# A change to a kernel

A Trainium2 kernel in raw Bass. Each change is traced through the code before it is run; then its result is given, and at the end why.

## The inputs

From the reference program:

~~~python
D_MODEL = 1024
BATCH = 1
SEQ = 512
DEPTH = 1
PLE_DIM = 256
M_HEADS = 4
M_HEAD_DIM = 128
M_WIDTH = M_HEADS * M_HEAD_DIM
M_CHUNK = 64
A_HEADS = 8
A_KV_GROUPS = 2
A_HEAD_DIM = 64
A_WIDTH = A_HEADS * A_HEAD_DIM
KV_WIDTH = A_KV_GROUPS * A_HEAD_DIM
CMP_BLOCK = 32
CMP_STRIDE = 16
CMP_HIDDEN = 128
SEL_BLOCK = 64
N_SELECT = 16
WINDOW = 512
A_Q_BLOCK = 32
ALIBI_MAX = 8.0
MIX_WIDTH = M_WIDTH + A_WIDTH
IN_WIDTH = 4 * M_WIDTH + 2 * M_HEADS + A_WIDTH + 6 * KV_WIDTH + 3 * A_HEADS
D_FF = 2048
CONV_WIDTH = 3
EPS = 1e-6
NEG = -1e30
BIG = 1e30
DEPTH_2 = 2
GRID_W = 64
N_META = 16
HEAD_DIM = 64
ATTN_HEADS = 8
ATTN_KV_HEADS = 2
ATTN_GROUP = ATTN_HEADS // ATTN_KV_HEADS
ATTN_WIDTH = ATTN_HEADS * HEAD_DIM
ATTN_KV_WIDTH = ATTN_KV_HEADS * HEAD_DIM
NA_HEADS = 8
NA_WIDTH = NA_HEADS * HEAD_DIM
NA_KH_MAX = 8
NA_KW = 16
Q_BLOCK = 128
ROPE_THETA = 10000.0
IN_COLS = ATTN_WIDTH * 2 + ATTN_KV_WIDTH * 2 + NA_WIDTH * 4 + D_MODEL * 2
_drawn_inputs = setup_inputs
def setup_inputs(seed=0):
    out = dict(first_inputs(seed))
    for name, value in second_inputs(seed + 1).items():
        if name != "x":
            out[name + "_2"] = value
    return out
def setup_inputs(seed=0):
    import zlib
    import numpy as np
    out = dict(_drawn_inputs(seed))
    spreads = {}
    factors = {'mlstm_norm_g': 3.014,
     'cmp_pos_k': 8.0,
     'cmp_pos_v': 8.0,
     'conv_b': 6.287,
     'ple_norm_g': 7.346,
     'norm_g_2': 6.982,
     'q_norm_g_2': 8.0,
     'k_norm_g_2': 8.0,
     'na_rpb_2': 8.0}
    for name, (base, spread) in spreads.items():
        noise = np.random.default_rng([zlib.crc32(name.encode()), seed]).standard_normal(out[name].shape)
        drawn = base * np.exp(spread * noise) if base else spread * noise
        out[name] = __import__('jax').numpy.asarray(drawn.astype(out[name].dtype))
    for name, factor in factors.items():
        out[name] = (out[name] * factor).astype(out[name].dtype)
    return out
~~~

## The kernel

This version passes the check below. Parts that the changes do not touch are left out, as marked.

~~~python
import math
from contextlib import ExitStack
import concourse.bass as bass
import numpy as np
from concourse import mybir
F32, F32R, BF16 = mybir.dt.float32, mybir.dt.float32r, mybir.dt.bfloat16
ALU, ACT, AX = mybir.AluOpType, mybir.ActivationFunctionType, mybir.AxisListType
P = 128
S, D = 512, 1024
KT, TT = D // P, S // P
EPS, NEG = 1e-6, -1e30
PLE, FF = 256, 2048
MH, MD = 4, 128
AH, AG, AD = 8, 2, 64
NH = 8
CB, CS, CH = 32, 16, 128
NC = (S - CB) // CS + 1
MW, AW, KW = MH * MD, AH * AD, AG * AD
Z_MQ, Z_MK, Z_MV, Z_MO = 0, MW, 2 * MW, 3 * MW
Z_MI = 4 * MW
Z_AQ = Z_MI + 2 * MH
Z_KC = Z_AQ + AW
Z_VC, Z_KS, Z_VS, Z_KX, Z_VX = (Z_KC + i * KW for i in range(1, 6))
Z_AG = Z_KC + 6 * KW
FOUR_ROWS = 4 * 4 * S
META = 16
T2 = S + META
HALF = T2 // 2
ROW = 576
GW, ROWS = 64, S // 64
NAW = 16
QB = P // ROWS
C_QA, C_KA, C_VA, C_ZA = 0, 512, 640, 768
# ... lines 34 to 39 stand in the diff
    dist = (S - P) + q[:, None] - np.arange(S)[None, :]
    out["ndist"] = np.where(dist >= 0, -dist, NEG)
    head = (q[:, None] // AD) * (AH // AG) + np.arange(AH // AG)[None, :]
    out["qscale"] = AD ** -0.5 * 2.0 ** (head + 1.0)
    out["later"] = np.where(q[None, :] >= q[:, None], 0.0, NEG)
    t = (np.arange(TT)[None, :] * P + q[:, None])[:, :, None, None]
    end = np.arange(32)[None, None, None, :] * CS + CB - 1
    slope = (2.0 ** -(np.arange(AH) + 1.0))[None, None, :, None]
    ok = (end <= t) & (np.arange(32) < NC)
    out["cbias"] = np.where(ok, -slope * (t - end), NEG) + 0 * slope
    out["cvalid"] = (ok + 0 * end)[:, :, 0, :]
    out["hsel"] = (q[:, None] // AD == np.arange(2)[None, :])
    blk = q[:, None] // META
    out["own_pair"] = (blk % 2 * 4 + blk // 2 == np.arange(AH)[None, :])
    out["own_head"] = (blk == np.arange(AH)[None, :])
    out["spread"] = ((q[:, None] % 64 == q[None, :] % META) & (q[:, None] % 64 < META))
    inv = (np.float32(10000.0) ** (-np.arange(0, 32, 2, dtype=np.float32) / np.float32(32))).astype(np.float32)
    n = np.arange(S)
    row = np.concatenate([n % ROWS, np.zeros(META, int)]).astype(np.float32)
    col = np.concatenate([n // ROWS, np.zeros(META, int)]).astype(np.float32)
    ang = np.concatenate([row[None] * inv[:, None]] * 2 + [col[None] * inv[:, None]] * 2)
    out["cos"] = np.tile(np.cos(ang), (2, 1))
    out["sin"] = np.tile(np.sin(ang), (2, 1)) * np.where(q[:, None] % 32 < 16, -1.0, 1.0)
    cc, jj = (q // ROWS)[:, None], (np.arange(2 * P) // ROWS)[None, :]
    for name, b in (("na_first", 0), ("na_inner", 1), ("na_last", GW // QB - 1)):
        c, j = QB * b + cc, QB * b - 8 + jj
        start = np.clip(c - NAW // 2, 0, GW - NAW)
        out[name] = np.where((j >= start) & (j < start + NAW), 0.0, NEG)
    sel = np.zeros((P, MH, P))
    for h in range(MH):
        sel[h, h] = 1.0
    out["pick"] = sel
    return {k: np.asarray(v, np.float32).reshape(P, -1) for k, v in out.items()}
PARAMS = [("ln1", 8), ("ln2", 8), ("ple", 8), ("fin1", 8), ("conv_w", 48), ("conv_b", 16), ("mnorm", 4),
          ("pe_k", 32), ("pe_v", 32), ("gate_b", 2), ("norm_a", 8), ("norm_b", 8), ("fin2", 8),
          ("qg_a", 1), ("qg_b", 1), ("kg_a", 1), ("kg_b", 1)]
def offsets(pairs):
    at, out = 0, {}
    for name, n in pairs:
        out[name] = (at, n)
        at += n
    return out, at
class Tally:
    def step(self, *operands, **options):
        return self
    matmul = transpose = activation = dma_start = then_inc = wait_ge = memset = step
    tensor_tensor = tensor_scalar = scalar_tensor_tensor = tensor_copy = reciprocal = step
    stream_shuffle = reduce_max = reduce_sum = tensor_tensor_scan = tensor_tensor_reduce = step
# ... lines 88 to 93 left out
    def wait_ge(self, sem, value):
        if self.passed.get(sem.name, 0) < value:
            self.e.wait_ge(sem, value)
            self.passed[sem.name] = value
# ... lines 98 to 113 left out
    def at(self, *event):
        return self.sem, self.value[event] if self.counted else self.value.get(event, self.step)
# ... lines 116 to 120 left out
    def at(self, *event):
        for s in self.signals:
            if s.has(*event):
                return s.at(*event)
        assert not self.signals[0].counted, event
        return self.signals[0].at(*event)
# ... lines 127 to 141 left out
def program(nc, A):
    ctx = ExitStack()
    with ctx:
        def semaphore(name):
            return ctx.enter_context(nc.semaphore(name))
        PE, AC, DV, PO, SP = queues = [Queue(e, n) for e, n in (
            (nc.tensor, "pe"), (nc.scalar, "act"), (nc.vector, "dve"), (nc.gpsimd, "pool"), (nc.sync, "sp"))]
# ... lines 149 to 168 left out
        def place(name, shape, dt, at):
            t = nc.alloc_sbuf_tensor_at(name, shape, dt, offset=at)
            n = 2 if dt == BF16 else 4
            return t, at + n * math.prod(shape[1:]) + (-n * math.prod(shape[1:])) % 64
# ... lines 173 to 191 left out
        ident, ones = fixed("identity", [P, P]), fixed("ones", [P, P])
# ... lines 193 to 207 left out
        bank = ctx.enter_context(nc.psum_tensor("bank", [P, 8, 512], F32))
        x_rows, _ = place("x_rows", [P, TT, D], F32, g_at)
        c = R
        mqT, c = place("mq", [P, MH, S], F32, c)
        mkT, c = place("mk", [P, MH, S], F32, c)
        mv, c = place("mv", [P, TT, MH, MD + 1], F32, c)
        mo, c = place("mo_gate", [P, TT, MW], F32, c)
        g4, c = place("gate_rows", [MH, 5, S], F32, c)
        ag_rows, _ = place("branch_gate_rows", [P, S], F32, c)
        negM, c = place("neg_M", [P, S], F32, c)
        decay, c = place("decay", [P, 2, S], F32, c)
        WT, c = place("mlstm_weights", [P, 2, TT, S], F32, c)
        assert c <= R_END, c
        row_1, pieces_1 = WT[:, :, TT - 1, 0:S // 2], [WT[:, i, TT - 1, 0:S // 2] for i in range(2)]
        gr = {n: g4[:, i, :] for i, n in enumerate(("f", "a", "b", "i", "m"))}
        c = g_at
        aqT, c = place("aq", [P, 4, S], F32, c)
        kvT, c = place("kv", [P, 4, S], F32, c)
        vs, c = place("vs", [P, 2, TT, KW], F32, c)
        ag, c = place("ag", [P, TT, 3 * AH], F32, c)
        col4, c = place("gate_columns", [P, 3, TT, MH], F32, c)
        msq, c = place("m_square", [P, 2, TT, MH], F32, c)
        late, c = place("later", [P, P], F32, c)
        pick, c = place("pick", [P, MH, P], F32, c)
        den, c = place("mlstm_den", [P, 4], F32, c)
        diag0, c = place("diag0", [P, 2, P], F32, c)
        msq_of, c = place("square_scratch", [P, P], F32, c)
        ndist, c = place("distance", [P, S], F32, c)
        cb, c = place("cmp_bias", [P, TT, AH * 32], F32, c)
        cv, c = place("cmp_valid", [P, TT, 32], F32, c)
        cw2, c = place("cmp_w2", [P, 2, 2 * AD], F32, c)
        assert c <= g_end, c - g_at
        vT, _ = place("v_features", [P, S], F32, work_at)
        c = work_at
        block, c = place("cmp_blocks", [P, CB // 2, 2 * NC], F32, c)
        hid, c = place("cmp_hidden", [P, 4, 32], F32, c)
        assert c <= R
        nsa_at = R + 3 * FOUR_ROWS + 4 * TT * MH * (MD + 1)
        a_sum, c = place("a_features", [P, 4, S], F32, R)
        sc_s, pr_s, pt_s = ([[None] * 2 for _ in range(2)] for _ in range(3))
        pr_at, pt_at, sc_at = c, R + 2 * FOUR_ROWS, work_at
        for n in range(2):
            for g in range(2):
                pr_s[n][g], pr_at = place(f"probs{n}_{g}", [P, S], F32, pr_at)
                pt_s[n][g], pt_at = place(f"probsT{n}_{g}", [P, TT, P], F32, pt_at)
                sc_s[n][g], sc_at = place(f"scores{n}_{g}", [P, S], F32, sc_at)
        assert pr_at <= R + 2 * FOUR_ROWS and pt_at <= nsa_at - FOUR_ROWS and sc_at <= R
        nstat, c = place("softmax_stats", [P, 6, 3, AH], F32, nsa_at)
        part, c = place("branch_part", [P, 512], F32, c)
        m_rows = [None, None]
        for n in range(2):
# ... lines 259 to 265 stand in the diff
        masks, after_masks = place("na_masks", [P, 3, 2 * P], F32, c)
        mask_at = R_END - 3 * 2 * 2 * P - 2 * P
        mask_at -= mask_at % 64
        maskb, c = place("na_mask16", [P, 3, 2 * P], BF16, mask_at)
        idb, _ = place("ident16", [P, P], BF16, c)
        c = R
        NB = 3
        conv, acc_, th = [None] * NB, [None] * NB, [None] * NB
        for n in range(NB):
            conv[n], c = place(f"conv_in{n}", [P, S + 2], F32, c)
            acc_[n], c = place(f"conv_out{n}", [P, S], F32, c)
            th[n], c = place(f"conv_tanh{n}", [P, S], F32, c)
        gate, c = place("ple_gate", [P, 4, S], F32, c)
        row_2, c = place("norm_row", [P, S], F32, c)
        assert c <= nsa_at
        A_hi, c = place("a_hi", [P, 4, S], F32R, after_masks)
        A_lo, c = place("a_lo", [P, 4, S], F32R, c)
        assert wide_end <= after_masks
        for n in range(2):
            n_factor[n], c = place(f"branch_factor{n}", [P, 4, P], F32, c)
        assert c <= R_END, (c, R_END)
        pp, c = place("p_projected", [P, KT, S], F32, after_masks)
        gain_sq = [None, None]
        for n in range(2):
            gain_sq[n], c = place(f"gained_squares{n}", [P, S], F32, c)
        assert c <= mask_at
        acc_g = tmp
        class Layer:
            pass
        layers, g_at_of = [], (h_at, g_at)
        for l in range(2):
            y, L = Layer(), "ab"[l]
            layers.append(y)
            y.L, y.last, y.n_out = L, l == 1, S if l == 1 else T2
            y.oa_hi, c = place(f"oa_hi_{L}", [P, 4, ROW], F32R, g_at if y.last else h_at)
            y.oa_lo, c = place(f"oa_lo_{L}", [P, 4, ROW], F32R, c)
            ob_at = c
            y.ob_hi, c = place(f"ob_hi_{L}", [P, 4, ROW], F32R, c)
            y.ob_lo, c = place(f"ob_lo_{L}", [P, 4, ROW], F32R, c)
            y.vb, c = place(f"vb_{L}", [P, 5, NH * AD], F32, ob_at)
            npt2_at = c
            y.cos, near_wide_at = place(f"cos_{L}", [P, T2], F32, c)
            y.sin, c = place(f"sin_{L}", [P, T2], F32, near_wide_at)
            y.v_own, c = place(f"v_own_{L}", [P, NH * AD], F32, c)
            assert c <= (g_end if y.last else g_at)
            y.q_hi, y.q_lo = [place(f"q_{n}_{L}", [P, 4, ROW], F32R, g_at_of[l] + 16 * ROW * i)[0]
                              for i, n in enumerate(("hi", "lo"))]
            y.qT, c = place(f"q_{L}", [P, 4, T2], F32, R)
            y.kT, c = place(f"k_{L}", [P, T2], F32, c)
# ... lines 315 to 348 left out
            wide, wide_end = place(f"inverse_{L}", [P, NH * AD], F32, gpt_end)
            near_wide, _ = place(f"near_inverse_{L}", [P, NH * AD], F32, near_wide_at)
            y.wide = {"g": wide, "n": near_wide}
# ... lines 352 to 429 left out
        product = signal(PE, "product")
# ... lines 431 to 724 left out
        def dv_diag(name, pieces, root=1):
            n = TT // len(pieces)
            for i, piece in enumerate(pieces):
                ins = DV.e.tensor_tensor(piece.rearrange("p (t q) -> p t q", t=n), ident[:, :].unsqueeze(1).broadcast_to([P, n, P]),
                                         var[:, root, n * i:n * i + n].unsqueeze(2).broadcast_to([P, n, P]), ALU.mult)
# ... lines 730 to 751 left out
        def sp_x_in():
            sp_table("ident", ident[:, :], ident_in)
# ... lines 754 to 798 left out
        def pe_x_in():
            for f in range(2):
                for t in range(TT):
                    b = TT * f + t
                    PE.wait_ge(*ident_in.at("ident"))
                    PE.wait_ge(*x_in[t][f].at())
                    for k in range(4):
                        ins = PE.e.transpose(bank[:, b, k * P:(k + 1) * P],
                                             x_rows[:, t, (4 * f + k) * P:(4 * f + k + 1) * P], ident[:, :])
# ... lines 808 to 868 left out
        def pe_gates():
# ... lines 870 to 883 left out
            for t in range(TT):
                ins = PE.e.transpose(bank[:, b, 32 * t:32 * t + 32], ag_rows[64:96, t * P:(t + 1) * P], ident[64:96, 64:96])
            ins.then_inc(*gates_turned())
        def pe_rows():
            PE.wait_ge(*row_step.at("f"))
            b = pe_bank(dense_1, "rows turned")
            for n, name in enumerate(("i", "m")):
                for t in range(TT):
                    ins = PE.e.transpose(bank[:, b, (n * TT + t) * MH:(n * TT + t + 1) * MH],
                                         gr[name][:, t * P:(t + 1) * P], ident[0:MH, 0:MH])
# ... lines 894 to 1030 left out
        def dv_mlstm_steps():
# ... lines 1032 to 1069 left out
            for t in range(TT):
# ... lines 1071 to 1076 left out
                DV.e.tensor_tensor(g, g, msq[:, 0, t, :].unsqueeze(2).broadcast_to([P, MH, MD]), ALU.mult).then_inc(*mo_made(t))
# ... lines 1078 to 1131 left out
        def dv_compress_steps():
            for n in range(2):
# ... lines 1134 to 1138 left out
                for g in range(AG):
                    rows = slice(g * AD, (g + 1) * AD)
                    for odd in range(2):
                        own = slice(odd * AD, (odd + 1) * AD)
                        ins = DV.e.tensor_tensor(block[own, :, g * NC:(g + 1) * NC], bass_windows(kvT[rows, n, odd:]),
                                                 pe[rows, odd::2].unsqueeze(2).broadcast_to([AD, CB // 2, NC]), ALU.add)
# ... lines 1145 to 1173 left out
        def pe_rest_steps():
# ... lines 1175 to 1179 left out
            for n in range(2):
# ... lines 1181 to 1192 left out
                for t in range(TT):
                    ins = PE.e.transpose(bank[:, b, t * P:(t + 1) * P], vT[:, t * P:(t + 1) * P], ident[:, :])
# ... lines 1195 to 1256 left out
        units_n = [u for t in range(TT) for u in [(t, 0, 0)] + [(t, br, j) for br in (1, 2) for j in range(0, 4, per_bank[t])]]
        number_n = {u: i for i, u in enumerate(units_n)}
# ... lines 1259 to 1263 left out
        n_factor_made = signal(AC, "n_factor_made")
        n_valued, n_stat, n_out = signal(PE, "n_valued"), signal(DV, "n_stat"), signal(DV, "n_out")
# ... lines 1266 to 1268 left out
        def is_last(unit):
            t, br, j0 = unit
            return br == 0 or j0 + per_bank[t] == 4
# ... lines 1272 to 1275 left out
        def pe_nsa_score(unit):
# ... lines 1277 to 1279 left out
            if i > 1:
                before = units_n[i - 2]
# ... lines 1282 to 1294 left out
        def dv_nsa_score(unit):
            t, br, j0 = unit
            i, n = number_n[unit], (t + 1) * P
            sc, b = sc_s[i % 2], score_bank(i)
            if i > 1:
                before = units_n[i - 2]
                DV.wait_ge(*(exp_of(before) if before[1] else n_soft.at("p", before[0])))
            DV.wait_ge(*n_scored.at(*unit))
            if t > 1:
                DV.wait_ge(*n_stat.at(t - 2, br, "inverse"))
            if br:
                for jj, g, h in heads_of(unit):
                    cols = slice(jj * n, (jj + 1) * n)
                    DV.e.tensor_tensor_reduce(sc[g][:, cols], bank[:, b + g, cols], ndist[:, S - n:S], -2.0 ** -(h + 1), 3e38,
                                              ALU.add, ALU.min, nstat[:, t % 2, br, h:h + 1]).then_inc(*n_taken(t, br, h))
                return
            for x in range(AH):
                ins = DV.e.scalar_tensor_tensor(sc[0][:, 32 * x:32 * x + 32], bank[:, b + x // 4, x % 4 * 32:x % 4 * 32 + 32],
                                                2.0 ** -(x + 1), cb[:, t, 32 * x:32 * x + 32], ALU.mult, ALU.add)
            ins.then_inc(*n_taken(t, 0, 0))
            s3 = sc[0][:, 0:256].rearrange("p (h n) -> p h n", h=AH)
            DV.wait_ge(*n_taken.at(t, 0, 0))
            DV.e.reduce_max(nstat[:, t % 2, 0, :], s3, AX.X).then_inc(*n_soft("max", t))
            DV.wait_ge(*n_soft.at("max", t))
            DV.e.tensor_tensor(s3, s3, nstat[:, t % 2, 0, :].unsqueeze(2).broadcast_to([P, AH, 32]),
                               ALU.subtract).then_inc(*n_soft("less", t))
            p3 = pr_s[i % 2][0][:, 0:256].rearrange("p (h n) -> p h n", h=AH)
            if i > 1:
                DV.wait_ge(*n_turned.at(i - 2, 0))
            DV.wait_ge(*n_exp.at(t, 0, 0))
            DV.e.reduce_sum(nstat[:, 2 + t % 2, 0, :], s3, AX.X).then_inc(*n_soft("sum", t))
            DV.e.tensor_tensor(p3, s3, cv[:, t, :].unsqueeze(1).broadcast_to([P, AH, 32]), ALU.mult).then_inc(*n_soft("p", t))
        def ac_nsa_score(unit):
            t, br, j0 = unit
            i, n = number_n[unit], (t + 1) * P
            sc = sc_s[i % 2]
            if br == 0:
                AC.wait_ge(*n_soft.at("less", t))
                AC.e.activation(sc[0][:, 0:256], sc[0][:, 0:256], ACT.Exp).then_inc(*n_exp(t, 0, 0))
                return
            for jj, g, h in heads_of(unit):
                cols = slice(jj * n, (jj + 1) * n)
                if i > 1:
                    for side in (g,) if units_n[i - 2][1] else (0, 1):
                        AC.wait_ge(*n_turned.at(i - 2, side))
                AC.wait_ge(*n_taken.at(t, br, h))
                AC.e.activation(pr_s[i % 2][g][:, cols], sc[g][:, cols], ACT.Exp, bias=nstat[:, t % 2, br, h:h + 1], scale=-1.0,
                                accum_out=nstat[:, 2 + t % 2, br, h:h + 1]).then_inc(*n_exp(t, br, h))
        def pe_nsa_factors(unit):
            t, br, j0 = unit
# ... lines 1345 to 1369 stand in the diff
                DV.wait_ge(*n_soft.at("sum", t))
            else:
                DV.wait_ge(*exp_of(unit))
            if t > 1:
                DV.wait_ge(*n_factor_made.at(t - 2, br, "wide"))
            DV.e.reciprocal(nstat[:, 4 + t % 2, br, :], nstat[:, 2 + t % 2, br, :]).then_inc(*n_stat(t, br, "inverse"))
            DV.wait_ge(*n_stat.at(t, br, "inverse"))
            DV.e.tensor_tensor(nstat[:, 4 + t % 2, br, :], nstat[:, 4 + t % 2, br, :], ag[:, t, :].rearrange("p (h b) -> p b h", b=3)[:, br, :],
                               ALU.mult).then_inc(*n_stat(t, br, "gated"))
        def ac_a_high(t):
            tile = slice(t * P, (t + 1) * P)
            AC.wait_ge(*n_out.at(t, 2, "added"))
            AC.e.activation(A_hi[:, :, tile], a_sum[:, :, tile], ACT.Copy).then_inc(*h_high("a", t))
        def pe_nsa_turn(unit):
            t, br, j0 = unit
            i = number_n[unit]
            pr = pr_s[i % 2]
            factors = i > 0 and is_last(units_n[i - 1])
            if factors:
# ... lines 1389 to 1395 stand in the diff
                    PE.wait_ge(*n_soft.at("p", t))
                    for x in range(4):
                        ins = PE.e.transpose(bank[0:32, 4 + g, x * P:(x + 1) * P], pr[0][:, (4 * g + x) * 32:(4 * g + x + 1) * 32],
                                             ident[:, :])
                else:
                    for jj in range(per_bank[t]):
                        PE.wait_ge(*n_exp.at(t, br, 4 * g + j0 + jj))
                        for k in range(t + 1):
                            cols = slice((jj * (t + 1) + k) * P, (jj * (t + 1) + k + 1) * P)
                            ins = PE.e.transpose(bank[:, 4 + g, cols], pr[g][:, cols], ident[:, :])
                ins.then_inc(*n_turned(i, g))
        def flip(unit, g):
            t, br, j0 = unit
            n = per_bank[t] * (t + 1) if br else TT
            rows = slice(0, P if br else NC)
            return pt_s[number_n[unit] % 2][g][rows, 0:n, :].rearrange("p t q -> p (t q)"), bank[rows, 4 + g, 0:n * P]
        def exped_with(i):
            return [u for u in units_n[i + (i > 0):i + 2] if is_last(u)]
# ... lines 1414 to 1428 stand in the diff
                if ready != units_n[0]:
                    ac_nsa_wide(ready)
        def dv_nsa_turn(unit):
            i = number_n[unit]
            dst, src = flip(unit, 1)
            for ready in exped_with(i):
                dv_nsa_inverse(ready)
            if i > 1:
                DV.wait_ge(*n_valued.at(i - 2))
            DV.wait_ge(*n_turned.at(i, 1))
            DV.e.tensor_copy(dst, src).then_inc(*n_flip_d(i, 1))
        def pe_nsa_value(unit):
            t, br, j0 = unit
            i, o = number_n[unit], 3 * t + br
            pt = pt_s[i % 2]
            if unit == units_n[-1]:
                pe_nsa_factors(unit)
            if j0 == 0 and o:
                PE.wait_ge(*n_out.at(*divmod(o - 1, 3), "out"))
            for g in range(2):
                PE.wait_ge(*n_flip.at(i, g))
            for jj in range(per_bank[t] if br else 4):
                cols = slice((j0 + jj) * P, (j0 + jj + 1) * P)
                for k in range(t + 1 if br else 1):
                    for g in range(2):
                        rows = slice(g * AD, (g + 1) * AD)
                        if br:
                            ins = PE.e.matmul(bank[rows, 1, cols], vs[:, br - 1, k, rows], pt[g][:, jj * (t + 1) + k, :],
                                              start=k == 0, stop=k == t)
                        else:
                            ins = PE.e.matmul(bank[rows, 1, cols], vcn[0:NC, rows], pt[g][0:NC, jj, :], start=True, stop=True)
# ... lines 1460 to 1467 stand in the diff
            t, br, j0 = unit
# ... lines 1469 to 1475 stand in the diff
            total, of_branch = a_sum[:, :, t * P:(t + 1) * P], part[:, :].rearrange("p (j q) -> p j q", j=4)
            DV.e.tensor_tensor(of_branch if br else total, bank[:, 1, :].rearrange("p (j q) -> p j q", j=4),
                               n_factor[o % 2][:, :, :], ALU.mult).then_inc(*n_out(t, br, "out"))
            if br:
                DV.wait_ge(*n_out.at(t, br, "out"))
                DV.e.tensor_tensor(total, total, of_branch, ALU.add).then_inc(*n_out(t, br, "added"))
        def pe_mlstm_out_steps():
            for k in range(4):
                b = pe_bank(dense_n, "m feat", k)
                for t in range(TT):
                    ins = PE.e.transpose(bank[:, b, t * P:(t + 1) * P], mo[:, t, k * P:(k + 1) * P], ident[:, :])
                ins.then_inc(*product("m feat", k))
                yield
            yield from pe_residual_steps(dense_n, "mix m", h_of("m"), 4, S)
        def ac_mlstm_out_steps():
            for k in range(4):
                if k > 1:
                    AC.wait_ge(*h_high.at("m", k - 2))
                    AC.wait_ge(*h_low.at("m", k - 2))
                ac_copy(m_rows[k % 2][:, :], bank[:, bank_of["m feat", k], :], ("m feat", k), param("mnorm", k))
                AC.wait_ge(*evac_a.at("m feat", k))
                AC.e.activation(H_hi[:, k, 0:S], m_rows[k % 2][:, :], ACT.Copy).then_inc(*h_high("m", k))
                yield
            yield from ac_residual_steps("mix m", S)
        def dv_mlstm_out_steps():
            for k in range(4):
                yield
            yield from dv_residual_steps("mix m", S)
        def po_mlstm_out():
            for k in range(4):
                PO.wait_ge(*evac_a.at("m feat", k))
                PO.wait_ge(*h_high.at("m", k))
                PO.e.tensor_tensor(H_lo[:, k, 0:S], m_rows[k % 2][:, :], H_hi[:, k, 0:S].bitcast(F32),
                                   ALU.subtract).then_inc(*h_low_p("m", k))
        def a_low(engine, t):
            tile = slice(t * P, (t + 1) * P)
            engine.wait_ge(*h_high.at("a", t))
            return engine.e.tensor_tensor(A_lo[:, :, tile], a_sum[:, :, tile], A_hi[:, :, tile].bitcast(F32), ALU.subtract)
        def pe_nsa():
            fence(PE, "mlstm")
            fill = pe_mlstm_out_steps()
            filled(units_n, first_steps(fill, 11), 11, pe_nsa_score, pe_nsa_turn, pe_nsa_value, apart=True)
            for t, br, j0 in units_n[-2:]:
                PE.wait_ge(*n_taken.at(t, br, heads_of((t, br, j0))[-1][2]))
            drain(fill)
            PE.close("nsa")
        def nsa_steps(fill, value, *stages_):
            given = 0
            for step in range(len(units_n) + 3):
                for stage_, behind in stages_:
                    if 0 <= step - behind < len(units_n):
                        stage_(units_n[step - behind])
                if step > 2:
                    value(units_n[step - 3])
                while given < 11 * min(step, len(units_n)) // len(units_n):
                    next(fill)
                    given += 1
        def ac_nsa():
            fence(AC, "mlstm")
            fill = ac_mlstm_out_steps()
            nsa_steps(fill, ac_nsa_value, (ac_nsa_turn, 2), (ac_nsa_score, 0), (ac_nsa_widen, 2))
            ac_a_high(TT - 1)
            drain(fill)
            AC.close("nsa")
# ... lines 1540 to 1546 stand in the diff
        def po_nsa():
            fence(PO, "mlstm")
            po_mlstm_out()
            for t in range(TT - 1):
                a_low(PO, t).then_inc(*h_low_p("a", t))
            PO.close("nsa")
        A_in = A_hi, A_lo, lambda k: (h_low_p.at("a", TT - 2), h_low_d.at("a", TT - 1))
# ... lines 1554 to 1560 stand in the diff
        def ac_mix_out():
            fence(AC, "nsa")
            drain(ac_residual_steps("ln2", S, gain="ln2", squares=True))
            AC.close("mix_out")
        def dv_mix_out():
            fence(DV, "nsa")
            drain(dv_residual_steps("ln2", S, gain="ln2", squares=True))
            DV.close("mix_out")
        p_in, masks_in, conv_zero = landing("p_in"), landing("masks_in"), signal(PO, "conv_zero")
        g_conv, g_step, g_tanh = signal(AC, "g_conv"), signal(DV, "g_step"), signal(AC, "g_tanh")
        g_high, g_low = signal(AC, "g_high"), signal(DV, "g_low")
        H2 = h_of("ln2")
        def g_of(p_):
            return G_hi, G_lo, lambda k: (g_high.at(KT * p_ + k), g_low.at(KT * p_ + k))
        def sp_ffn():
            sp_fetch(first_unit["ffn"] + RING)
            fence(SP, "nsa")
            SP.e.dma_start(p_rows[:, :, :], A["p"].rearrange("(t q) d -> q t d", q=P)).then_inc(*p_in("p"))
            SP.e.dma_start(meta[:, :], A["meta"][:, :]).then_inc(*p_in("meta"))
            for n, name in enumerate(("na_first", "na_inner", "na_last")):
                sp_table(name, masks[:, n, :], masks_in)
        def pe_ffn():
            for p_ in range(2):
                for c in range(KT * p_, KT * p_ + KT):
                    w = pe_unit()
                    banks = [pe_bank(dense_6, "gate", c), pe_bank(dense_6, "val", c)]
                    pe_features(H2, KT, w, [columns(0)], S, banks[:1]).then_inc(*product("gate", c))
                    if c == 0:
                        pe_sums("ln2", S)
                    pe_features(H2, KT, w, [columns(P)], S, banks[1:]).then_inc(*product("val", c))
                    unit_end[w[2]] = ("val", c)
                    if c == 0:
                        pe_row("ln2", [row_2[:, :]])
                drain(pe_residual_steps(dense_6, "ple" if p_ else "half", g_of(p_), KT, S))
        def ac_ffn():
            fence(AC, "mix_out", [PE])
            ac_row("ln2", [row_2[:, :]])
            def conv_in(c):
                n = c % NB
                if c >= NB:
                    AC.wait_ge(*g_high.at(c - NB))
                    AC.wait_ge(*g_low.at(c - NB))
                AC.wait_ge(*evac_d.at("gate", c))
                AC.e.activation(acc_[n][:, :], conv[n][:, 2:S + 2], ACT.Identity, scale=param("conv_w", 32 + c),
                                bias=param("conv_b", c)).then_inc(*g_conv(c))
            def tanh(c):
                n = c % NB
                AC.wait_ge(*g_step.at(c, 2))
                AC.e.activation(th[n][:, :], acc_[n][:, :], ACT.Tanh, scale=0.5).then_inc(*g_tanh(c))
# ... lines 1610 to 1680 left out
        def po_ffn():
# ... lines 1682 to 1684 left out
            PO.e.tensor_copy(idb[:, :], ident[:, :])
# ... lines 1686 to 1699 left out
        def pe_ple():
            PE.wait_ge(*p_in.at("meta"))
            for q in range(4):
# ... lines 1703 to 1711 left out
                if q == 0:
                    for k in range(2):
                        b = pe_bank(dense_6, "p", k)
                        for t in range(TT):
                            ins = PE.e.transpose(bank[:, b, t * P:(t + 1) * P], p_rows[:, t, k * P:(k + 1) * P], ident[:, :])
                        ins.then_inc(*product("p", k))
                    PE.wait_ge(*mean_made.at("ple"))
                    for k in range(KT):
                        ins = PE.e.transpose(bank[:, 7, k * META:(k + 1) * META], meta[:, k * P:(k + 1) * P],
                                             ident[0:META, 0:META])
# ... lines 1722 to 1913 left out
        def pe_z_steps(l, half_):
            y, act = layers[l], h_of("norm_" + layers[l].L)
            for a in range(2):
                w = pe_unit()
                for jj in range(2):
                    key = ("z", l, half_, 2 * a + jj)
                    b = pe_bank(dense_l[l], *key)
                    pe_features(act, KT, w, [columns(jj * P)], y.n_out, [b]).then_inc(*product(*key))
# ... lines 1922 to 1925 left out
        def ac_z_steps(l, half_):
            y = layers[l]
            n = y.n_out
# ... lines 1929 to 1937 left out
        def dv_z_steps(l, half_):
            y = layers[l]
            n = y.n_out
# ... lines 1941 to 2023 left out
        def dv_rope(l, r, dst):
# ... lines 2025 to 2029 left out
            DV.e.stream_shuffle(y.rsin[:, :], gained_r[n][:, :], SWAP).then_inc(*rope_step(l, r, 0))
# ... lines 2031 to 2036 left out
        def dv_keys(l):
# ... lines 2038 to 2042 left out
            DV.e.scalar_tensor_tensor(y.ks[:, 0, 0:TT, :], bank[:, 7, 0:2 * TT].rearrange("p (t g) -> p t g", t=TT), 1.0 / AD,
                                      var[:, 7, 0:TT].unsqueeze(2).broadcast_to([P, TT, 2]), ALU.mult, ALU.add)
# ... lines 2045 to 2061 left out
        def pe_values(l):
# ... lines 2063 to 2065 left out
            for t in range(TT):
                PE.e.transpose(bank[:, b4, t * P:(t + 1) * P], y.z[:, 1, t * P:(t + 1) * P], ident[:, :])
            PE.e.transpose(bank[0:META, b4 + 1, 0:P], y.z[:, 1, S:T2], ident[:, :]).then_inc(*product("va", l))
        def dv_scaled_keys(l):
# ... lines 2070 to 2073 left out
            DV.e.tensor_copy(kw.rearrange("p t (g d) -> p t g d", g=2), y.ks[:, 1, 0:TT, :].unsqueeze(3).broadcast_to([P, TT, 2, AD]))
            DV.e.tensor_copy(y.z[:, 0, P:2 * P].rearrange("p (g d) -> p g d", g=2),
                             y.ks[:, 1, TT, :].unsqueeze(2).broadcast_to([P, 2, AD])).then_inc(*k_wide(l))
# ... lines 2077 to 2100 left out
        def pe_scaled_keys(l):
# ... lines 2102 to 2104 left out
            for t in range(TT):
                PE.e.transpose(bank[:, b4, t * P:(t + 1) * P], y.z[:, t, 0:P], ident[:, :])
            PE.e.transpose(bank[:, b4 + 1, 0:META], y.z[0:META, 0, P:2 * P], ident[0:META, 0:META]).then_inc(*product("kscale", l))
        def dv_queries(l, j):
# ... lines 2109 to 2118 left out
            if j % 2:
                cols = slice(2 * j - 2, 2 * j + 2)
                DV.wait_ge(*q_summed.at(l, j + 1))
                DV.e.tensor_tensor(y.rs[:, 0, 0:TT, cols],
                                   bank[:, 7, 16:16 + TT * AH].rearrange("p (t x) -> p t x", t=TT)[:, :, cols],
                                   var[:, 6, 0:TT].unsqueeze(2).broadcast_to([P, TT, 4]), ALU.add).then_inc(*q_mean(l, j))
# ... lines 2125 to 2238 left out
        def dv_layer_row(l):
# ... lines 2240 to 2246 left out
            DV.e.tensor_scalar(y.row[0:META, S:T2], ident[0:META, 0:META], var[0:META, 1, TT:TT + 1], None, ALU.mult)
# ... lines 2248 to 2256 left out
        def dv_qkv(l, fill):
# ... lines 2258 to 2277 left out
            for g in range(2):
                ins = DV.e.tensor_tensor(y.v_own[:, :].rearrange("p (j g d) -> p g j d", j=4, g=2)[:, g, :, :],
                                         bank[:, b, g * AD:(g + 1) * AD].unsqueeze(1).broadcast_to([P, 4, AD]),
                                         own_pair[:, 4 * g:4 * g + 4].unsqueeze(2).broadcast_to([P, 4, AD]), ALU.mult)
# ... lines 2282 to 2335 left out
        def dv_meta_probs(l, ph, t, qn, scale=None):
            y = layers[l]
            st, pm_, sm = y.stat[0:qn, t % 2, :, :], y.pm[t % 2], meta_view(t, qn)
            if scale is not None:
                DV.e.tensor_tensor(pm_[0:qn, :, :], sm, scale.unsqueeze(2).broadcast_to([qn, AH, META]),
# ... lines 2341 to 2343 left out
            DV.e.tensor_tensor(pm_[0:qn, :, :], sm, st[:, 1, :].unsqueeze(2).broadcast_to([qn, AH, META]),
# ... lines 2345 to 2351 left out
        def pe_meta_turn(l, ph, t, qn):
            at = 2 * P + t % 2 * P
            PE.wait_ge(*m_exp.at(l, ph, t))
            PE.e.transpose(bank[:, 7, at:at + qn], layers[l].pm[t % 2][0:qn, :, :].rearrange("p x m -> p (x m)"),
                           ident[0:qn, 0:qn]).then_inc(*m_turned(l, ph, t))
# ... lines 2357 to 2371 left out
        def dv_tile_out(l, ph, t, qn, first, dst):
# ... lines 2373 to 2385 left out
            if first:
                ins = DV.e.tensor_tensor(dst.rearrange("p (h d) -> p h d", h=AH),
                                         bank[0:qn, 6, 0:NH * AD].rearrange("p (h d) -> p h d", h=AH),
                                         src.unsqueeze(2).broadcast_to([qn, AH, AD]), ALU.mult)
# ... lines 2390 to 2409 left out
        def pe_inverse(l, ph, t):
            for j in range(4):
                PE.wait_ge(*inverse_wide.at(l, ph, t))
                ins = PE.e.transpose(bank[:, 4, j * P:(j + 1) * P], layers[l].wide[ph][:, j * P:(j + 1) * P], ident[:, :])
            ins.then_inc(*product("inverse", l, ph, t))
        def ac_inverse(l, ph, t):
# ... lines 2416 to 2418 left out
            AC.e.activation(layers[l].wide[ph][:, :].rearrange("p (x d) -> p x d", x=AH),
                            layers[l].stat[:, t % 2, 5, :].unsqueeze(2).broadcast_to([P, AH, AD]), ACT.Copy).then_inc(*inverse_wide(l, ph, t))
# ... lines 2421 to 2425 left out
        def pe_gqa(l, fill):
# ... lines 2427 to 2454 left out
            def turn(item):
# ... lines 2456 to 2462 left out
                for k in range(TT):
                    ins = PE.e.transpose(bank[:, 4 + i % 2, k * P:(k + 1) * P], y.gpr[i % 3][:, k * P:(k + 1) * P], ident[:, :])
# ... lines 2465 to 2603 left out
        def pe_meta_queries(l, fill):
# ... lines 2605 to 2617 left out
            for k in range(TT):
                PE.e.transpose(bank[:, 4, k * P:(k + 1) * P], y.gpr[n % 3][:, k * P:(k + 1) * P], ident[:, :])
            PE.e.transpose(bank[0:META, 7, P:2 * P], y.pm[0][:, 0, :], ident[:, :]).then_inc(*mq_turned(l))
# ... lines 2621 to 2628 left out
            PE.e.transpose(bank[:, 5, 0:P], y.gpt[(n + 1) % 3][:, 0, :], ident[:, :]).then_inc(*product("meta rows", l))
# ... lines 2630 to 2680 left out
        def ac_gated_features(l, after):
            y, n = layers[l], layers[l].n_out
# ... lines 2683 to 2686 left out
        def dv_gated_features(l, after):
            y, n = layers[l], layers[l].n_out
# ... lines 2689 to 2704 left out
        def po_gated_features(l):
            y, n = layers[l], layers[l].n_out
# ... lines 2707 to 2729 left out
        def dv_near_meta(l):
            y = layers[l]
            DV.wait_ge(*product.at("meta features", l))
# ... lines 2733 to 2735 left out
        def ac_near_high(l, k):
            y, n = layers[l], layers[l].n_out
# ... lines 2738 to 2741 left out
        def dv_near_low(l, k):
            y, n = layers[l], layers[l].n_out
# ... lines 2744 to 2757 left out
        def pe_na(l, fill):
# ... lines 2759 to 2767 left out
            def score(item):
# ... lines 2769 to 2780 left out
                for view in views:
                    PE.e.matmul(view, idb[:, :], maskb[:, which, m0:m0 + kn].unsqueeze(1).broadcast_to([P, 2, kn]), start=True,
# ... lines 2783 to 2791 left out
            def turn(item):
# ... lines 2793 to 2799 left out
                for r, (p0, pn, _) in enumerate(bands[t]):
                    for n in range(2):
                        at = (2 * r + n) * P
                        ins = PE.e.transpose(bank[0:pn, 4 + i % 2, at:at + P], y.npr[i % 4][:, n, p0:p0 + pn], ident[:, :])
# ... lines 2804 to 2833 left out
            if not y.last:
# ... lines 2835 to 2841 left out
                for k in range(4):
                    ins = PE.e.transpose(bank[:, 7, k * META:(k + 1) * META], y.ometa[:, k * P:(k + 1) * P], ident[0:META, 0:META])
                ins.then_inc(*product("meta features", l))
# ... lines 2845 to 2850 left out
        def near_read(l):
            return product.at("tile", l, "n", TT - 1) if layers[l].last else product.at("meta features", l)
# ... lines 2853 to 2903 left out
        def dv_na(l, fill):
# ... lines 2905 to 2909 left out
            DV.e.tensor_tensor(y.v_own[:, :].rearrange("p (h d) -> p h d", h=NH), bank[:, 6, :].rearrange("p (h d) -> p h d", h=NH),
                               own_head.unsqueeze(2).broadcast_to([P, NH, AD]), ALU.mult).then_inc(*evac_d("vown2", l))
# ... lines 2912 to 2992 left out
        def pe_mixed_steps(l):
# ... lines 2994 to 2997 left out
            for q in range(4):
                for kind, kts in (("mg", KT), ("mo", 4)):
                    for which in range(2):
                        act = act_h if kind == "mg" else act_o[which]
                        w = pe_unit()
                        for j in range(2):
# ... lines 3004 to 3006 left out
                            pe_features(act, kts, w, [columns(j * P)], y.n_out, [b]).then_inc(*product(*key))
# ... lines 3008 to 3011 left out
        def ac_mixed_steps(l):
            y = layers[l]
            n = y.n_out
# ... lines 3015 to 3033 left out
        def dv_mixed_steps(l):
            y = layers[l]
            n = y.n_out
# ... lines 3037 to 3066 left out
        def pe_mixed(l, mix):
            y = layers[l]
            drain(mix)
            for k, _ in enumerate(pe_residual_steps(dense_m[l], mixed_after(l), mixed_of(l), KT, y.n_out)):
# ... lines 3071 to 3073 left out
        def ac_mixed(l, mix):
# ... lines 3075 to 3077 left out
            drain(ac_residual_steps(mixed_after(l), y.n_out, gain=None if y.last else "norm_b", squares=True,
                                    after=ac_gained if y.last else None))
            AC.close(("mixed", l))
        def dv_mixed(l, mix):
# ... lines 3082 to 3093 left out
            drain(dv_residual_steps(mixed_after(l), y.n_out, gain=None if y.last else "norm_b", squares=True,
# ... lines 3095 to 3101 left out
        def pe_rows_out(f, ks, tiles):
            for t in tiles:
# ... lines 3104 to 3109 left out
                for k in ks:
                    PE.wait_ge(*gained.at(k))
                    ins = PE.e.transpose(bank[:, b, k % 4 * P:(k % 4 + 1) * P], Y[:, k, t * P:(t + 1) * P], ident[:, :])
# ... lines 3113 to 3231 left out
def kernel(**inputs):
# ... lines 3233 to 3261 left out
    w_o_attn = f["w_o_attn_2"].reshape(2, AG, 4, AD, D).transpose(0, 2, 1, 3, 4).reshape(2, AW, D)
    w_out = f["w_out"][0]
    w_out = _np.concatenate([w_out[:MW], w_out[MW:].reshape(AG, 4, AD, D).transpose(1, 0, 2, 3).reshape(AW, D)])
# ... lines 3265 to 3280 left out
~~~

## The check

Each version is built for the chip and then run in the instruction-level simulator with its race detector on. The run must end, and the outputs must be finite and agree with the reference within bounds. A version can fail by a data race, a semaphore race, a deadlock, NaN or inf, wrong values, a read of memory that it has not written, or a refusal by the build. The simulator fills memory that was never written with NaN and refuses most reads of bytes that still belong to an earlier tile.

## Change 1, to the kernel above

~~~diff
--- before.py
+++ after.py
@@ -34,6 +34,7 @@
 C_QB, C_KB, C_VB, C_ZB, C_GA, C_GB = 1280, 1792, 2304, 2816, 3328, 4352
 DCP = 2 * NAW - 1 + 16
 SWAP = [(i + 16) % 32 for i in range(32)]
+LANE = [[j] * 32 for j in range(4)]
 def constants():
     q = np.arange(P)
     out = {"ident": np.eye(P)}
@@ -259,7 +260,7 @@
             m_rows[n], c = place(f"m_features{n}", [P, S], F32, c)
         n_wide, n_factor = [None, None], [None, None]
         for n in range(2):
-            n_wide[n], c = place(f"branch_inverse{n}", [P, AW], F32, c)
+            n_wide[n], c = place(f"branch_inverse{n}", [P, P], F32, c)
         wide_end = c
         p_rows, c = place("p_rows", [P, TT, PLE], F32, nsa_at)
         meta, c = place("meta_rows", [META, D], F32, c)
@@ -1345,25 +1346,28 @@
             wide = n_wide[(3 * t + br) % 2]
             PE.wait_ge(*n_flip.at(number_n[unit], 0))
             PE.wait_ge(*n_factor_made.at(t, br, "wide"))
-            for j in range(4):
-                ins = PE.e.transpose(bank[:, 4, j * P:(j + 1) * P], wide[:, j * P:(j + 1) * P], ident[:, :])
-            ins.then_inc(*product("n factors", t, br))
+            PE.e.transpose(bank[:, 4, 0:P], wide[:, :], ident[:, :]).then_inc(*product("n factors", t, br))
         def ac_nsa_wide(unit):
             t, br, j0 = unit
             n = 3 * t + br
             if n > 1:
                 AC.wait_ge(*product.at("n factors", *divmod(n - 2, 3)))
             AC.wait_ge(*n_stat.at(t, br, "gated"))
-            AC.e.activation(n_wide[n % 2][:, :].rearrange("p (j g d) -> p g j d", j=4, g=2),
-                            nstat[:, 4 + t % 2, br, :].rearrange("p (g j) -> p g j", g=2).unsqueeze(3).broadcast_to([P, 2, 4, AD]),
+            AC.e.activation(n_wide[n % 2][:, :].rearrange("p (g r j) -> p g r j", g=2, j=4),
+                            nstat[:, 4 + t % 2, br, :].rearrange("p (g j) -> p g j", g=2).unsqueeze(2).broadcast_to([P, 2, 16, 4]),
                             ACT.Copy).then_inc(*n_factor_made(t, br, "wide"))
-        def ac_nsa_factors(unit):
+        def dv_nsa_factors(unit):
             t, br, j0 = unit
             n = 3 * t + br
             if n > 1:
-                AC.wait_ge(*n_out.at(*divmod(n - 2, 3), "out"))
-            AC.wait_ge(*product.at("n factors", t, br))
-            AC.e.activation(n_factor[n % 2][:, :, :].rearrange("p j q -> p (j q)"), bank[:, 4, :], ACT.Copy).then_inc(*n_factor_made(t, br, "features"))
+                DV.wait_ge(*n_out.at(*divmod(n - 2, 3), "out"))
+            DV.wait_ge(*product.at("n factors", t, br))
+            for j in range(4):
+                ins = DV.e.stream_shuffle(n_factor[n % 2][:, j, :], bank[:, 4, 0:P], LANE[j])
+            ins.then_inc(*n_stat(t, br, "features"))
+        def dv_nsa_spread(unit):
+            if is_last(unit) and unit != units_n[-1]:
+                dv_nsa_factors(unit)
         def dv_nsa_inverse(unit):
             t, br, j0 = unit
             if br == 0:
@@ -1389,7 +1393,7 @@
                 pe_nsa_factors(units_n[i - 1])
             for g in (1, 0) if factors else (0, 1):
                 if factors and g == 0:
-                    PE.wait_ge(*n_factor_made.at(*units_n[i - 1][:2], "features"))
+                    PE.wait_ge(*n_stat.at(*units_n[i - 1][:2], "features"))
                 elif i:
                     PE.wait_ge(*n_flip.at(i - 1, g))
                 if br == 0:
@@ -1414,15 +1418,12 @@
         def ac_nsa_turn(unit):
             i = number_n[unit]
             dst, src = flip(unit, 0)
-            if i > 1 and is_last(units_n[i - 1]):
-                ac_nsa_factors(units_n[i - 1])
             if i > 1:
                 AC.wait_ge(*n_valued.at(i - 2))
             AC.wait_ge(*n_turned.at(i, 0))
             AC.e.activation(dst, src, ACT.Copy).then_inc(*n_flip_a(i, 0))
             if i == 0:
                 ac_nsa_wide(unit)
-                ac_nsa_factors(unit)
         def ac_nsa_widen(unit):
             i = number_n[unit]
             for ready in exped_with(i):
@@ -1460,8 +1461,6 @@
             ins.then_inc(*n_valued(i))
         def ac_nsa_value(unit):
             i = number_n[unit]
-            if unit == units_n[-1]:
-                ac_nsa_factors(unit)
             if i and units_n[i - 1][1] == 2 and is_last(units_n[i - 1]):
                 ac_a_high(units_n[i - 1][0])
         def dv_nsa_value(unit):
@@ -1469,7 +1468,9 @@
             i, o = number_n[unit], 3 * t + br
             if not is_last(unit):
                 return
-            DV.wait_ge(*n_factor_made.at(t, br, "features"))
+            if unit == units_n[-1]:
+                dv_nsa_factors(unit)
+            DV.wait_ge(*n_stat.at(t, br, "features"))
             DV.wait_ge(*n_valued.at(i))
             if br == 2 or br and t:
                 DV.wait_ge(*n_out.at(*((t, 1) if br == 2 else (t - 1, 2)), "added"))
@@ -1540,7 +1541,7 @@
         def dv_nsa():
             fence(DV, "mlstm")
             fill = dv_mlstm_out_steps()
-            nsa_steps(fill, dv_nsa_value, (dv_nsa_score, 0), (dv_nsa_turn, 2))
+            nsa_steps(fill, dv_nsa_value, (dv_nsa_spread, 3), (dv_nsa_score, 0), (dv_nsa_turn, 2))
             a_low(DV, TT - 1).then_inc(*h_low_d("a", TT - 1))
             drain(fill)
             DV.close("nsa")
@@ -1554,7 +1555,7 @@
         def pe_mix_out():
             PE.wait_ge(*x_added.at("mix m", KT - 2))
             PE.wait_ge(*n_flip.at(len(units_n) - 1, 1))
-            PE.wait_ge(*n_factor_made.at(TT - 1, 2, "features"))
+            PE.wait_ge(*n_stat.at(TT - 1, 2, "features"))
             PE.wait_ge(*n_out.at(TT - 1, 2, "out"))
             drain(pe_residual_steps(dense_6, "ln2", A_in, 4, S))
             PE.close("mix_out")
~~~

### Trace

1. The diff in order:
   - `LANE` holds four 32-entry masks, all 0, 1, 2 or 3.
   - `n_wide` shrinks from [P, 512] to [P, P].
   - `pe_nsa_factors` makes one transpose into bank 4, columns 0:128, instead of four.
   - `ac_nsa_wide` writes `(g r j)` columns.
   - `ac_nsa_factors` becomes `dv_nsa_factors`: four `stream_shuffle` calls from bank 4 into `n_factor[n % 2]`, signalled on `n_stat(..., "features")`.
   - `dv_nsa_spread` is new.
   - PE turn, DV value and `pe_mix_out` wait on `n_stat` "features".
   - ACT loses its factor calls. The last unit's factors are made in `dv_nsa_value`.
   - `dv_nsa` runs spread at lag 3, ahead of score.

2. Index arithmetic. The view `(g r j)` with g=2, j=4 over 128 columns gives r=16. The column is 64g + 4r + j and holds head 4g + j. The input is [P,2,4], unsqueezed at 2 and broadcast to [P,2,16,4]; the shapes match. After the transpose, row 64g + 4r + j holds that head's factor for each query. `LANE[j]` makes every row of a quadrant read row j of that quadrant: rows j, 32+j, 64+j, 96+j. Row 32+j is g=0, r=8; row 64+j is g=1, r=0; row 96+j is g=1, r=8. So `n_factor[64g+d, j, q]` is head 4g+j for every d in 0..63. The old layout placed `(j g d)` and transposed block j, giving the same value. Values agree.

3. Are all bytes written? The ACT copy fills all 128 columns of `n_wide`, and the transpose fills all 128 partitions of bank 4 columns 0:128. The four shuffles fill j = 0..3, 128 columns each, which is the whole [P,4,P] tile that `dv_nsa_value` reads. No gap.

4. Is the shuffle legal from PSUM? The existing call shuffles F32 from `gained_r[n]` into `y.rsin`. The new source is F32 PSUM at an aligned start, and the destination is SBUF. The Trainium skill's VectorE page lists `STREAM_SHUFFLE` with a 1× rate for any PSUM operand, and its GPSIMD page says the shuffle permutes and broadcasts. A repeated lane is therefore a broadcast. Each quadrant reads only itself, so the limit on cross-quadrant routing does not enter. There is one tensor input, so no two-input PSUM rule applies. `stream_shuffle` is already in `Tally`.

5. Space. `n_wide` shrinks by 384*4 = 1536 bytes per copy. `p_rows` restarts at `nsa_at`, and `n_factor` comes from the chain at `after_masks`, so nothing else moves. `assert wide_end <= after_masks` only gains slack.

6. Bank 4 reuse. PE writes the factors after `n_flip.at(number_n[unit], 0)`, so ACT's read of bank 4 has ended. DVE reads after `product.at("n factors", t, br)`. PE then overwrites bank 4 in the g=0 pass after `n_stat.at(..., "features")`. That increment sits on the fourth shuffle. Could an earlier shuffle still be reading? The engine queue is strict FIFO, and the skill's VectorE page says a held-back next op starts only once the pipe empties. All four run on one engine, so the last one's completion covers them. The g=1 transposes go to bank 5 meanwhile.

7. `n_factor` ordering on DVE. Writing slot n%2 needs the value multiply of n-2 finished: `DV.wait_ge(*n_out.at(*divmod(n - 2, 3), "out"))` does that. The reader waits for "features" before its multiply, so the same-engine read after write has a semaphore. For the first use, `fence(DV, "mlstm")` stands before both.

8. Waits removed from ACT: `n_out` of n-2 and `product` of n. Did anything else on ACT rest on them? `ac_nsa_wide` has its own `product` wait for n-2, covering the WAR on `n_wide`. `ac_a_high` waits for `n_out` "added". The flip waits on `n_valued` and `n_turned`. In `ac_nsa_score`, `accum_out` overwrites the row from t-2 after `n_taken`, which DVE gives only after waiting for "inverse" of t-2. Nothing is bared.

9. First trips, with units 0=(0,0,0), 1=(0,1,0), 2=(0,2,0). At DVE step 2 come score(2) and turn(0), which makes inverses for units 0 and 1. ACT step 2: turn(0) then wide(0), score(2), wide(1). PE turn(1): factors(0), bank 5 after flip(0,1), then features(0). DVE step 3 opens with spread(0), which needs only product(0). ACT turn(1) waits for PE's g=0 pass, which that spread releases. No cycle here.

10. Middle trip, i with unit i-1 last. PE turn(i) needs features(i-1), issued at DVE step i+2 before score(i+2) and turn(i). The product needs wide(i-1), made at ACT step i, and flip(i-1,0), at ACT step i+1. Both precede ACT's turn(i). `n_out` of n-2 was issued on DVE at step i or sooner.

11. Is there a new dependency? DVE reaches step i+2 only after value(i-2) at step i+1, which waits for `n_valued(i-2)`, and after that step's fill. So PE must issue value(i-2) before turn(i). The body of `filled` is left out. `nsa_steps` pairs turn(s-2) with value(s-3), which puts value(i-2) one step before turn(i); if PE follows that pairing, it is met. The fill counts demanded of DVE after step i+1 are those ACT already had to meet before its own factor copy. The residual step bodies are not printed, so this closes on the printed schedule only.

12. Last trip. Spread skips `units_n[-1]`. PE value(last) opens with `pe_nsa_factors`, whose wide was made by `ac_nsa_widen` of unit N-2 at step N. DVE value(last) waits for product, shuffles, waits for features and `n_valued`, then multiplies. PE needs both flips, already issued at step N+1. Every branch gets "features" exactly once.

13. Semaphore values. "features" joins `n_stat`, incremented by DVE only, in queue order. ACT's "gated" wait for unit i+1 now counts features(i-1), which precedes it in the same DVE step and does not depend on that ACT wait. Thresholds stay monotone, so no other increment can meet them early.

14. After the phase, `pe_mix_out` waits for features, `n_out` and flip(last, 1) before reusing banks; flip(last, 0) precedes the last factors transpose. Bank 4's final reader is covered.

15. Weighing: mapping, coverage, buffer reuse and phase ends all close. The riskiest new access is the DVE read of bank 4 between PE writes, closed by `PE.wait_ge(*n_stat.at(*units_n[i - 1][:2], "features"))`. The residual risk is a deadlock from the unseen PE interleave in step 11. The forecast is a pass.

Verdict before the run: it passes the check (chance of passing: 82 in 100).

### Result

The version passed the check.

## Why change 1 passed

A near version deadlocked:

~~~text
DeadlockException: Deadlock detected!
simulate(): machine quiescent with 42 timeline(s) still parked — deadlock:
  core 0 I-11042: parked on SemWait { wait: SyncWait { sync_type: semaphore, id: 166, ant_name: Some("n_turned"), wait_mode: sem_ge_imm, wait_value: Some(4), wait_reg: None }, receive_overhead_ns: 8 }
  core 0 I-13146: parked on SemWait { wait: SyncWait { sync_type: semaphore, id: 166, ant_name: Some("n_turned"), wait_mode: sem_ge_imm, wait_value: Some(4), wait_reg: None }, receive_overhead_ns: 11 }
[cut]
~~~

From that version to this one:

~~~diff
--- before.py
+++ after.py
@@ -1366,4 +1366,7 @@
                 ins = DV.e.stream_shuffle(n_factor[n % 2][:, j, :], bank[:, 4, 0:P], LANE[j])
             ins.then_inc(*n_stat(t, br, "features"))
+        def dv_nsa_spread(unit):
+            if is_last(unit) and unit != units_n[-1]:
+                dv_nsa_factors(unit)
         def dv_nsa_inverse(unit):
             t, br, j0 = unit
@@ -1430,6 +1433,4 @@
             i = number_n[unit]
             dst, src = flip(unit, 1)
-            if i > 0 and is_last(units_n[i - 1]):
-                dv_nsa_factors(units_n[i - 1])
             for ready in exped_with(i):
                 dv_nsa_inverse(ready)
@@ -1541,5 +1542,5 @@
             fence(DV, "mlstm")
             fill = dv_mlstm_out_steps()
-            nsa_steps(fill, dv_nsa_value, (dv_nsa_score, 0), (dv_nsa_turn, 2))
+            nsa_steps(fill, dv_nsa_value, (dv_nsa_spread, 3), (dv_nsa_score, 0), (dv_nsa_turn, 2))
             a_low(DV, TT - 1).then_inc(*h_low_d("a", TT - 1))
             drain(fill)
~~~

The tight spot is where the spread sits on DVE relative to scoring. With 3=(1,0,0), the branch-0 part of `dv_nsa_score` runs `DV.wait_ge(*n_turned.at(i - 2, 0))`, that is `n_turned(1,0)`. PE raises it only after the g=0 pass of unit 1, which first waits for "features" of unit 0, because unit 0 is a last unit.

Here `(dv_nsa_spread, 3)` precedes `(dv_nsa_score, 0)`. At step 3 DVE issues features(0), which needs only the factors product, and then scores unit 3.

The near version called `dv_nsa_factors(units_n[i - 1])` inside `dv_nsa_turn`, after the score of the same step. DVE then waited for PE's turn, while PE waited for a shuffle queued behind that wait.

The message fits: unit 0 gives `n_turned` counts 1 and 2, and unit 1 turns g=1 (3), then g=0 (4). Both printed parks want 4. They are likely DVE's score of unit 3 and ACT's `ac_nsa_turn` of unit 1; the message does not name engines.

The deciding rule comes from the code: an engine's own stream must issue a signal before a wait that depends on it. `per_bank` is not printed; the value 4 agrees with one unit per branch in tile 0.

On a chip. No chip run of this version is shown, and a pass in the simulator leaves that open.

The trace in hindsight. The forecast was right. Step 11 overstates one thing: `dv_nsa_value(i-2)` waits for `n_valued(i-2)` only where unit i-2 is the last of its branch, since it returns early otherwise. This does not change the outcome. Step 10 decided it: features(i-1) is "issued at DVE step i+2 before score(i+2)". It never says why that order matters. Neither it nor step 9 names `DV.wait_ge(*n_turned.at(i - 2, 0))`, the wait that closes the near version's cycle, and step 15 named bank 4 as the riskiest new access and placed the remaining deadlock risk in PE's interleave. Step 11 rested on the left-out body of `filled` and on unprinted residual steps. The simulator pass settles that doubt for PE's interleave there, and it settles that the builder and simulator accept the repeated-lane shuffle from PSUM.

To carry over. When work that releases another engine moves onto a queue with staged steps, list every wait issued earlier in the same step, those inside one branch kind included, and check that none needs the signal being moved.
